# A change to a kernel

A Trainium2 kernel in Tile. Each change is traced through the code before it is run; then its result is given, and at the end why.

## The inputs

From the reference program:

~~~python
D_MODEL = 1024
BATCH = 1
SEQ = 512
DEPTH = 1
N_MEM = 256
XATTN_HEADS = 4
XATTN_HEAD_DIM = D_MODEL // XATTN_HEADS
D_FF = 2816
GLA_HEADS = 4
GLA_DK = 64
GLA_DV = 128
GLA_KEY_W = GLA_HEADS * GLA_DK
GLA_VAL_W = GLA_HEADS * GLA_DV
GATE_RANK = 16
GATE_TAU = 16.0
CHUNK = 64
CONV_W = 512
CONV_K = 3
D_MIX = GLA_VAL_W + CONV_W
EPS = 1e-6
IN_SPLITS = (GLA_KEY_W, GLA_KEY_W, GLA_VAL_W, GLA_VAL_W, GATE_RANK, GATE_RANK,
             CONV_W, CONV_W, CONV_W)
D_IN = sum(IN_SPLITS)
kernel_name = "hybrid_gla_shortconv_macaron_memxattn"
_drawn_inputs = setup_inputs
def setup_inputs(seed: int = 0) -> dict:
    key = jax.random.key(seed)
    ks = iter(jax.random.split(key, 40))
    def dense(shape, fan_in):
        return jax.random.normal(next(ks), shape, jnp.float32) * (fan_in ** -0.5)
    def gain(shape):
        return 1.0 + 0.02 * jax.random.normal(next(ks), shape, jnp.float32)
    def small(shape, scale=0.02, offset=0.0):
        return offset + scale * jax.random.normal(next(ks), shape, jnp.float32)
    L = DEPTH
    return {
        "x": jax.random.normal(next(ks), (BATCH, SEQ, D_MODEL), jnp.float32),
        "mem": jax.random.normal(next(ks), (BATCH, N_MEM, D_MODEL), jnp.float32),
        "ffn1_norm": gain((L, D_MODEL)),
        "ffn1_w_gate": dense((L, D_MODEL, D_FF), D_MODEL),
        "ffn1_w_up": dense((L, D_MODEL, D_FF), D_MODEL),
        "ffn1_w_down": dense((L, D_FF, D_MODEL), D_FF),
        "mix_norm": gain((L, D_MODEL)),
        "w_in": dense((L, D_MODEL, D_IN), D_MODEL),
        "gate_fwd_w": dense((L, GATE_RANK, GLA_KEY_W), GATE_RANK),
        "gate_fwd_b": small((L, GLA_KEY_W), 0.5, 1.0),
        "gate_bwd_w": dense((L, GATE_RANK, GLA_KEY_W), GATE_RANK),
        "gate_bwd_b": small((L, GLA_KEY_W), 0.5, 1.0),
        "gla_norm": gain((L, GLA_VAL_W)),
        "conv_w": dense((L, CONV_K, CONV_W), CONV_K),
        "conv_b": small((L, CONV_W)),
        "w_out": dense((L, D_MIX, D_MODEL), D_MIX),
        "xattn_norm": gain((L, D_MODEL)),
        "mem_norm": gain((L, D_MODEL)),
        "xattn_w_q": dense((L, D_MODEL, D_MODEL), D_MODEL),
        "xattn_w_kv": dense((L, D_MODEL, 2 * D_MODEL), D_MODEL),
        "xattn_w_o": dense((L, D_MODEL, D_MODEL), D_MODEL),
        "ffn2_norm": gain((L, D_MODEL)),
        "ffn2_w_gate": dense((L, D_MODEL, D_FF), D_MODEL),
        "ffn2_w_up": dense((L, D_MODEL, D_FF), D_MODEL),
        "ffn2_w_down": dense((L, D_FF, D_MODEL), D_FF),
        "final_norm": gain((D_MODEL,)),
    }
def setup_inputs(seed=0):
    import zlib
    import numpy as np
    out = dict(_drawn_inputs(seed))
    spreads = {}
    factors = {'ffn1_norm': 4.826,
     'gate_bwd_w': 2.696,
     'gla_norm': 8.0,
     'conv_b': 5.562,
     'xattn_norm': 8.0,
     'mem_norm': 8.0,
     'ffn2_norm': 8.0,
     'final_norm': 2.805}
    for name, (base, spread) in spreads.items():
        noise = np.random.default_rng([zlib.crc32(name.encode()), seed]).standard_normal(out[name].shape)
        drawn = base * np.exp(spread * noise) if base else spread * noise
        out[name] = __import__('jax').numpy.asarray(drawn.astype(out[name].dtype))
    for name, factor in factors.items():
        out[name] = (out[name] * factor).astype(out[name].dtype)
    return out
~~~

## The kernel

This version passes the check below. Lines that stand in the diff are not repeated here, as marked.

~~~python
from contextlib import ExitStack
import concourse.bass as bass
import concourse.tile as tile
from concourse import mybir
from concourse.masks import make_identity
from concourse._compat import with_exitstack
F32 = mybir.dt.float32
F32R = mybir.dt.float32r
I32 = mybir.dt.int32
AF = mybir.ActivationFunctionType
ALU = mybir.AluOpType
AX = mybir.AxisListType
P = 128
T = 512
D = 1024
KD = D // P
DFF = 2816
KF = DFF // P
NM = 256
EPS = 1e-6
H = 4
NCH = 8
@with_exitstack
def layer_kernel(ctx: ExitStack, tc: tile.TileContext, t: dict, outT: bass.AP):
    nc = tc.nc
    const = ctx.enter_context(tc.tile_pool(name="const", bufs=1))
    resid = ctx.enter_context(tc.tile_pool(name="resid", bufs=1))
    wpool = ctx.enter_context(tc.tile_pool(name="wpool", bufs=2))
    act = ctx.enter_context(tc.tile_pool(name="act", bufs=1))
# ... lines 30 to 50 stand in the diff
        nc.tensor.matmul(ps, lhsT=wlo, rhs=xhi, start=False, stop=stop)
    def mm_cols(ps, w, x, ks, first=True, last=True, tok=slice(0, T)):
        whi, wlo = w
        for n, (kw, kx) in enumerate(ks):
# ... lines 55 to 60 stand in the diff
    mhalf = const.tile([P, 4], F32, name="mhalf")
    nc.gpsimd.memset(mhalf, -0.5)
# ... lines 63 to 81 stand in the diff
        nc.scalar.activation(hi, src, AF.Copy)
        nc.vector.tensor_tensor(lo, src, hi.bitcast(F32), ALU.subtract)
    def scaled_split(src, g, hi, lo):
        nc.scalar.activation(hi, src, AF.Copy, scale=g)
# ... lines 86 to 98 stand in the diff
        nc.vector.tensor_tensor(dg.rearrange("p (i c) -> p i c", c=P), ident.unsqueeze(1).broadcast_to([P, n, P]),
                                r.unsqueeze(2).broadcast_to([P, n, P]), ALU.mult)
        ps = bank(f"sp_{name}")[:, 0:n * P]
        nc.tensor.matmul(ps, lhsT=ones, rhs=dg, start=True, stop=True)
        return ps
    class Norm:
# ... lines 105 to 121 stand in the diff
            rstd = tmp.tile([P, T], F32, tag="rstd", name=f"rstd_{self.name}", bufs=1)
# ... lines 123 to 129 stand in the diff
            a = tmp.tile([P, T], F32, tag="fa", name=f"fa_{name}{f}")
            nc.vector.tensor_tensor(a, pg, rstd, ALU.mult)
            s = tmp.tile([P, T], F32, tag="fs", name=f"fs_{name}{f}")
            nc.scalar.activation(s, a, AF.Silu)
            b = tmp.tile([P, T], F32, tag="fb", name=f"fb_{name}{f}")
            nc.vector.tensor_tensor(b, pu, rstd, ALU.mult)
            h = tmp.tile([P, T], F32, tag="fh", name=f"fh_{name}{f}")
            nc.gpsimd.tensor_tensor(h, s, b, ALU.mult)
# ... lines 138 to 189 stand in the diff
    nc.gpsimd.memset(mb, 1.0)
    nc.gpsimd.affine_select(mf, mf, pattern=[[1, P]], compare_op=ALU.is_ge, fill=0.0, base=0, channel_multiplier=-1)
    nc.gpsimd.affine_select(mb, mb, pattern=[[-1, P]], compare_op=ALU.is_ge, fill=0.0, base=0, channel_multiplier=1)
    nc.gpsimd.memset(mf[0:64, 64:128], 0.0)
    nc.gpsimd.memset(mb[64:128, 0:64], 0.0)
    rst = big("rst")
    nc.gpsimd.memset(rst, 1.0)
    nc.gpsimd.memset(rst[0:64, 0:T:64], 0.0)
    nc.gpsimd.memset(rst[64:128, 63:T:64], 0.0)
    zps = bank("zps")
    mm_cols(zps, unit(win["z"], D, "wz"), xs, ALL)
    rtok = nmix.tok()
    q2 = [big(f"q2_{h}") for h in range(H)]
    k2 = [big(f"k2_{h}") for h in range(H)]
    def qk_mm(key, j):
        ps = bank(f"{key}ps{j}")
        mm_cols(ps, unit(win[key][j], D, f"w{key}{j}"), xs, ALL)
        return ps
    def qk_out(dst, ps, j, sc, name):
        s = tmp.tile([P, T], F32, tag="fb", name=f"{name}s{j}")
        nc.vector.scalar_tensor_tensor(s, ps, sc, rstd, ALU.mult, ALU.mult)
        for hh in range(2):
            src = s[hh * 64:(hh + 1) * 64, :]
# ... lines 213 to 218 stand in the diff
    qk_out(q2, qps0, 0, 0.125, "q")
    qk_out(q2, qk_mm("q", 1), 1, 0.125, "q")
    lgs, ts = [], []
    for h in range(H):
        ps = bank(f"gps{h}")
        nc.tensor.matmul(ps, lhsT=gatew[:, h * P:(h + 1) * P], rhs=zs, start=True, stop=True)
        ta = big(f"ta{h}")
        nc.scalar.activation(ta, ps, AF.Abs, bias=headc[:, h:h + 1])
        mn = big(f"mn{h}")
        nc.vector.tensor_scalar(mn, ps, headc[:, h:h + 1], 0.0, ALU.add, ALU.min)
        lgs.append(mn)
# ... lines 230 to 239 stand in the diff
        for kk in range(2):
            k = 2 * j + kk
            c = slice(kk * T, (kk + 1) * T)
            for i in range(4):
                tk = slice(i * P, (i + 1) * P)
                nc.tensor.matmul(vps[i], lhsT=xs[k][0][:, tk], rhs=whi[:, c], start=(k == 0), stop=False)
                nc.tensor.matmul(vps[i], lhsT=xs[k][0][:, tk], rhs=wlo[:, c], start=False, stop=False)
                nc.tensor.matmul(vps[i], lhsT=xs[k][1][:, tk], rhs=whi[:, c], start=False, stop=(k == KD - 1))
    v = []
    for i in range(4):
        vi = big(f"v{i}")
        nc.vector.tensor_scalar_mul(vi, vps[i], rtok[:, i:i + 1])
        v.append(vi)
    qin, kin, kst, dec = [], [], [], []
    for h in range(H):
        nc.vector.tensor_tensor(lgs[h], lgs[h], ts[h], ALU.subtract)
        bc = ts[h]
        nc.vector.tensor_tensor_scan(bc[0:64, :], rst[0:64, :], lgs[h][0:64, :], 0.0, ALU.mult, ALU.add)
        nc.vector.tensor_tensor_scan(bc[64:128, ::-1], rst[64:128, ::-1], lgs[h][64:128, ::-1], 0.0, ALU.mult, ALU.add)
        blh = small.tile([P, NCH], F32, tag="bl", name=f"bl{h}", bufs=4)
        nc.vector.tensor_copy(blh[0:64, :], bc[0:64, 63:T:64])
        nc.vector.tensor_copy(blh[64:128, :], bc[64:128, 0:T:64])
        df = lgs[h]
# ... lines 263 to 269 stand in the diff
        nc.vector.tensor_tensor(kn, k2[h], df, ALU.mult)
        kst.append(kn)
        e1 = df
        nc.scalar.activation(e1, bc, AF.Exp, scale=1.0 / 16.0)
        nc.vector.tensor_tensor(q2[h], q2[h], e1, ALU.mult)
        qin.append(q2[h])
        nc.scalar.activation(bc, bc, AF.Exp, scale=-1.0 / 16.0)
        nc.vector.tensor_tensor(k2[h], k2[h], bc, ALU.mult)
        kin.append(k2[h])
    FW, BW = slice(0, 64), slice(64, 128)
    osn = [None] * H
    def gla(h):
        tp = bank(f"tp{h}")
        for i in range(4):
            nc.tensor.transpose(tp[:, i * P:(i + 1) * P], kst[h][:, i * P:(i + 1) * P], ident)
        kn = big(f"kn{h}")
        nc.scalar.copy(kn, tp)
# ... lines 287 to 292 stand in the diff
        dS = [bank(f"dS{h}{i}") for i in range(2)]
        for n in range(NCH):
            r = slice((n % 2) * 64, (n % 2) * 64 + 64)
            nc.tensor.matmul(dS[n % 2][:, (n // 2) * P:(n // 2 + 1) * P],
                             lhsT=kn[r, (n // 2) * P:(n // 2 + 1) * P], rhs=v[n // 2][r, h * P:(h + 1) * P],
                             start=(n < 2), stop=(n >= NCH - 2), skip_group_check=True)
        def ds(rows, n):
            return dS[n % 2][rows, (n // 2) * P:(n // 2 + 1) * P]
        nc.vector.tensor_copy(S(FW, 1), ds(FW, 0))
        nc.vector.tensor_copy(S(BW, NCH - 2), ds(BW, NCH - 1))
        for s in range(1, NCH - 1):
            nc.vector.scalar_tensor_tensor(S(FW, s + 1), S(FW, s), dec[h][FW, s:s + 1], ds(FW, s), ALU.mult, ALU.add)
# ... lines 305 to 325 stand in the diff
            c = slice(i * P, (i + 1) * P)
            nc.tensor.matmul(ops[:, c], lhsT=v[i][:, h * P:(h + 1) * P], rhs=att[:, c],
                             start=(i == 0), stop=False, skip_group_check=True)
        for n in range(NCH):
            c = slice(n * 64, (n + 1) * 64)
            nc.tensor.matmul(ops[:, c], lhsT=S(slice(0, P), n), rhs=qin[h][:, c],
                             start=False, stop=(n == NCH - 1), skip_group_check=True)
        o = big(f"o{h}")
        nc.vector.tensor_copy(o, ops)
# ... lines 335 to 341 stand in the diff
        osn[h] = o
        yield
    mixed = [None] * KD
    rstd2 = big("rstd2")
    nc.vector.tensor_tensor(rstd2, rstd, rstd, ALU.mult)
    def conv(j):
        cps = bank(f"cps{j}")
        mm_cols(cps, unit(win["c"][j], D, f"wc{j}"), xs, ALL)
        cs = tmp.tile([P, T], F32, tag="fa", name=f"cs{j}")
        nc.vector.tensor_tensor(cs, cps, rstd2, ALU.mult)
        yield
        xps = bank(f"xps{j}")
        mm_cols(xps, unit(win["x"][j], D, f"wx{j}"), xs, ALL)
        u = tmp.tile([P, T], F32, tag="fh", name=f"u{j}")
        nc.vector.tensor_tensor(u, xps, cs, ALU.mult)
        cv = tmp.tile([P, T], F32, tag="fb", name=f"cv{j}")
        nc.scalar.activation(cv, u, AF.Identity, scale=convc[:, j, 1:2], bias=convc[:, j, 3:4])
        nc.vector.scalar_tensor_tensor(cv[:, 1:T], u[:, 0:T - 1], convc[:, j, 0:1], cv[:, 1:T], ALU.mult, ALU.add)
        nc.vector.scalar_tensor_tensor(cv[:, 0:T - 1], u[:, 1:T], convc[:, j, 2:3], cv[:, 0:T - 1], ALU.mult, ALU.add)
        yield
        bps = bank(f"bps{j}")
        mm_cols(bps, unit(win["b"][j], D, f"wb{j}"), xs, ALL)
        bs = tmp.tile([P, T], F32, tag="fs", name=f"bs{j}")
        nc.vector.tensor_tensor(bs, bps, rstd, ALU.mult)
        nc.gpsimd.tensor_tensor(cv, bs, cv, ALU.mult)
        ch, cl = big(f"ch{j}", F32R), big(f"cl{j}", F32R)
# ... lines 368 to 389 stand in the diff
            ps = bank(f"mkps{n}")
            whi, wlo = unit(t["wk"][n], D, f"wk{n}")
            for k in range(KD):
                c = slice(k * P, (k + 1) * P)
                mm3(ps[:, 0:NM], whi[:, c], wlo[:, c], ms[k][:, 0:NM], ms[k][:, NM:2 * NM], k == 0, k == KD - 1)
            kf = tmp.tile([P, T], F32, tag="fa", name=f"mkf{n}")[:, 0:NM]
            nc.vector.tensor_tensor(kf, ps[:, 0:NM], mr, ALU.mult)
            m2 = big(f"mk{n}", F32R)
            split(kf, m2[:, 0:NM], m2[:, NM:2 * NM])
            mk.append(m2)
            yield
    mv = []
    def mem_values():
        mvp = [[bank(f"mvp{i}{c}") for c in range(2)] for i in range(2)]
        for k in range(KD):
            whi, wlo = unit(t["wv"][k], D, f"wmv{k}")
            for i in range(2):
                for c in range(2):
                    cs = slice(c * T, (c + 1) * T)
                    mh, ml = ms[k][:, i * P:(i + 1) * P], ms[k][:, NM + i * P:NM + (i + 1) * P]
                    nc.tensor.matmul(mvp[i][c], lhsT=mh, rhs=whi[:, cs], start=(k == 0), stop=False)
                    nc.tensor.matmul(mvp[i][c], lhsT=mh, rhs=wlo[:, cs], start=False, stop=False)
                    nc.tensor.matmul(mvp[i][c], lhsT=ml, rhs=whi[:, cs], start=False, stop=(k == KD - 1))
            if k < KD - 1:
                yield
        for i in range(2):
            row = []
            for c in range(2):
                vf = tmp.tile([P, T], F32, tag="fb", name=f"mvf{i}{c}")
                nc.vector.tensor_scalar_mul(vf, mvp[i][c], mrt[:, i:i + 1])
                vh, vl = big(f"mvh{i}{c}", F32R), big(f"mvl{i}{c}", F32R)
                split(vf, vh, vl)
                row.append((vh, vl))
            mv.append(row)
        yield
    def silu_r():
        for h in range(H):
            rps = bank(f"rps{h}")
            mm_cols(rps, unit(win["r"][h], D, f"wr{h}"), xs, ALL)
            a = tmp.tile([P, T], F32, tag="fa", name=f"ra{h}")
            nc.vector.tensor_tensor(a, rps, rstd, ALU.mult)
            s = tmp.tile([P, T], F32, tag="fs", name=f"rs{h}")
            nc.scalar.activation(s, a, AF.Silu)
            nc.gpsimd.tensor_tensor(s, s, osn[h], ALU.mult)
            ah, al = big(f"ah{h}", F32R), big(f"al{h}", F32R)
            split(s, ah, al)
            mixed[h] = (ah, al)
            yield
    def chain(gens):
        for g in gens:
            yield from g
    def skewed(gens, lag):
        gens, live, n = list(gens), [], 0
        while gens or live:
            if gens and n % lag == 0:
                live.append(gens.pop(0))
            n += 1
            for g in list(live):
                if next(g, g) is g:
                    live.remove(g)
                else:
# ... lines 451 to 471 stand in the diff
        pass
    def project(w, src, order, nxt, name):
        for d in range(KD):
            ps = bank(f"pp_{name}{d}")
            mm_cols(ps, unit(w[d], D, f"{name}{d}"), src, order)
            nc.vector.tensor_tensor(x[d], ps, x[d], ALU.add)
            nxt.add(d)
    nxa = Norm(GXA, "nxa")
    project(t["wout"], mixed, [(i, (i + 4) % KD) for i in range(KD)], nxa, "wo")
    sc = small.tile([P, 4], F32, tag="sc", name="sc", bufs=1)
    qx = []
    def queries(n):
        ps = bank(f"qxps{n}")
        mm_cols(ps, unit(t["wq"][n], D, f"wq{n}"), xs, ALL)
        qh, ql = big(f"qxh{n}", F32R), big(f"qxl{n}", F32R)
        nc.scalar.activation(qh, ps, AF.Copy)
        nc.vector.tensor_tensor(ql, ps, qh.bitcast(F32), ALU.subtract)
        qx.append((qh, ql))
    p_t = {}
    def scores(h):
        pe2 = [big(f"pe{h}{i}") for i in range(2)]
        p_t[h] = [pe2[i // 2][:, (i % 2) * NM:(i % 2 + 1) * NM] for i in range(4)]
        for i in range(4):
            sp = bank(f"sp{h}{i}")
            tk = slice(i * P, (i + 1) * P)
            for j in range(2):
                n = 2 * h + j
                kh, kl = mk[n][:, 0:NM], mk[n][:, NM:2 * NM]
                nc.tensor.matmul(sp[:, 0:NM], lhsT=qx[n][0][:, tk], rhs=kh, start=(j == 0), stop=False)
                nc.tensor.matmul(sp[:, 0:NM], lhsT=qx[n][0][:, tk], rhs=kl, start=False, stop=False)
                nc.tensor.matmul(sp[:, 0:NM], lhsT=qx[n][1][:, tk], rhs=kh, start=False, stop=(j == 1))
            pe = p_t[h][i]
            mx = small.tile([P, 1], F32, tag="mx", name=f"mx{h}{i}", bufs=4)
            nc.vector.reduce_max(mx, sp[:, 0:NM], AX.X)
            nb = small.tile([P, 1], F32, tag="nb", name=f"nb{h}{i}", bufs=4)
            nc.vector.scalar_tensor_tensor(nb, mx, -1.0, sc[:, i:i + 1], ALU.mult, ALU.mult)
            sm = small.tile([P, 1], F32, tag="sm", name=f"sm{h}{i}", bufs=4)
            nc.scalar.activation(pe, sp[:, 0:NM], AF.Exp, scale=sc[:, i:i + 1], bias=nb, accum_out=sm)
            ri = small.tile([P, 1], F32, tag="ri", name=f"ri{h}{i}", bufs=4)
            nc.vector.reciprocal(ri, sm)
            nc.vector.tensor_scalar_mul(pe, pe, ri)
    pts = {}
    def turn(h):
        pts[h] = []
        for m in range(2):
            tp = bank(f"xtp{h}{m}")
            for i in range(4):
                nc.tensor.transpose(tp[:, i * P:(i + 1) * P], p_t[h][i][:, m * P:(m + 1) * P], ident)
            ph, pl = big(f"pth{h}{m}", F32R), big(f"ptl{h}{m}", F32R)
            nc.scalar.activation(ph, tp, AF.Copy)
            nc.vector.tensor_tensor(pl, tp, ph.bitcast(F32), ALU.subtract)
            pts[h].append((ph, pl))
    xo = []
    def values(h):
        for j in range(2):
            n = 2 * h + j
            op = bank(f"xop{n}")
            for m in range(2):
                cs = slice((n % 4) * P, (n % 4 + 1) * P)
                vh, vl = mv[m][n // 4]
                mm3(op, vh[:, cs], vl[:, cs], pts[h][m][0], pts[h][m][1], m == 0, m == 1)
            oh, ol = big(f"xoh{n}", F32R), big(f"xol{n}", F32R)
            nc.scalar.activation(oh, op, AF.Copy)
# ... lines 535 to 542 stand in the diff
        queries(2 * h + 1)
        turn(h - 1)
        if h > 1:
            values(h - 2)
    scores(H - 1)
    values(H - 2)
    n2 = Norm(G2, "n2")
    early = 2
    wo = []
    for d in range(early):
        wo.append((bank(f"pp_wx{d}"), unit(t["wxo"][d], D, f"wx{d}")))
        mm_cols(wo[d][0], wo[d][1], xo, ALL[:6], True, False)
    turn(H - 1)
    wo.append((bank(f"pp_wx{early}"), unit(t["wxo"][early], D, f"wx{early}")))
    mm_cols(wo[early][0], wo[early][1], xo, ALL[:6], True, False)
    values(H - 1)
    for d in range(KD):
        if d < len(wo):
            ps = wo[d][0]
            mm_cols(ps, wo[d][1], xo, ALL[6:], False, True)
        else:
            ps = bank(f"pp_wx{d}")
# ... lines 565 to 571 stand in the diff
def _rows(w, g):
    k, n = w.shape
    return w.reshape(k // (P * g), g, P, n).transpose(0, 2, 1, 3).reshape(k // (P * g), P, g * n)
def _layout(i):
# ... lines 576 to 582 stand in the diff
        a[f"w{n}gu"] = np.stack([_cols(i[f"{f}_w_gate"][0]), _cols(i[f"{f}_w_up"][0])], axis=1)
        a[f"w{n}d"] = _cols(i[f"{f}_w_down"][0])
    w = i["w_in"][0]
    a["win_q"], a["win_k"] = _cols(w[:, 0:256]), _cols(w[:, 256:512])
    a["win_v"], a["win_r"] = _rows(w[:, 512:1024], 2), _cols(w[:, 1024:1536])
    z = np.zeros((D, P), w.dtype)
    z[:, 0:32] = w[:, 1536:1568]
    a["win_z"] = _cols(z)[0]
    a["win_b"], a["win_c"], a["win_x"] = (_cols(w[:, s:s + 512]) for s in (1568, 2080, 2592))
    gw = np.zeros((32, H, 2, 64), w.dtype)
    gw[0:16, :, 0, :] = i["gate_fwd_w"][0].reshape(16, H, 64)
    gw[16:32, :, 1, :] = i["gate_bwd_w"][0].reshape(16, H, 64)
    a["gatew"] = gw.reshape(32, H * P)
    gb = np.concatenate([i["gate_fwd_b"][0].reshape(H, 64), i["gate_bwd_b"][0].reshape(H, 64)], axis=1)
    a["headc"] = np.concatenate([gb.T, i["gla_norm"][0].reshape(H, P).T], axis=1)
    cv = np.concatenate([i["conv_w"][0], i["conv_b"]], axis=0)
    a["convc"] = cv.reshape(4, 4, P).transpose(2, 1, 0)
    a["wout"] = _cols(i["w_out"][0][np.r_[512:1024, 0:512]])
    a["wq"], a["wxo"] = _cols(i["xattn_w_q"][0]), _cols(i["xattn_w_o"][0])
    a["wk"], a["wv"] = _cols(i["xattn_w_kv"][0][:, :D]), _rows(i["xattn_w_kv"][0][:, D:], 1)
    return {k: np.ascontiguousarray(v) for k, v in a.items()}
def kernel(**inputs):
    import numpy as np
    import concourse.bacc as bacc
    from concourse.bass_utils import run_bass_kernel_spmd
    arrays = _layout({k: np.asarray(v) for k, v in inputs.items()})
    nc = bacc.Bacc("TRN2", target_bir_lowering=False, num_devices=1)
    aps = {n: nc.dram_tensor(f"in_{n}", a.shape, mybir.dt.from_np(a.dtype), kind="ExternalInput").ap()
           for n, a in arrays.items()}
    aps["win"] = {n[4:]: aps[n] for n in arrays if n.startswith("win_")}
    out = nc.dram_tensor("out_T", (D, T), F32, kind="ExternalOutput").ap()
    with tile.TileContext(nc) as tc:
        layer_kernel(tc, aps, out)
    r = run_bass_kernel_spmd(nc, [{f"in_{n}": a for n, a in arrays.items()}], core_ids=[0])
    return np.ascontiguousarray(r.results[0]["out_T"].T)[None]
~~~

## The check

Each version is built for the chip and then run in the instruction-level simulator with its race detector on. The run must end, and the outputs must be finite and agree with the reference within bounds. A version can fail by a data race, a semaphore race, a deadlock, NaN or inf, wrong values, a read of memory that it has not written, or a refusal by the build. The simulator fills memory that was never written with NaN and refuses most reads of bytes that still belong to an earlier tile. Tile gives a tile its slot at its first write; tiles of one tag take their slots in the order in which the code first writes them, while other ready work may be reordered; a deadlock over slots is found when the kernel is built.

## Change 1, to the kernel above

~~~diff
--- before.py
+++ after.py
@@ -30,21 +30,26 @@
     tmp = ctx.enter_context(tc.tile_pool(name="tmp", bufs=2))
     small = ctx.enter_context(tc.tile_pool(name="small", bufs=2))
     psum = ctx.enter_context(tc.tile_pool(name="psum", bufs=8, space=bass.MemoryType.PSUM))
+    def after(later, earlier):
+        tc.add_manual_dep(later.ins, earlier.ins.name,
+                          mybir.DependencyInfo(mybir.DependencyClass.NoSync, mybir.DependencyReason.DATA),
+                          reason="order of the activation tables")
     def bank(name):
         return psum.tile([P, T], F32, tag="bank", name=name)
     def big(name, dt=F32):
         return act.tile([P, T], dt, tag="big", name=name, bufs=44)
-    def unit(src, n, name, pieces=1):
+    def unit(src, n, name):
         raw = wpool.tile([P, n], F32, tag="raw", name=f"raw_{name}", bufs=4)
         hi = wpool.tile([P, n], F32R, tag="whi", name=f"whi_{name}", bufs=3)
         lo = wpool.tile([P, n], F32R, tag="wlo", name=f"wlo_{name}", bufs=3)
-        m = n // pieces
-        for i in range(pieces):
-            c = slice(i * m, (i + 1) * m)
-            nc.sync.dma_start(raw[:, c], src[:, c])
-            nc.scalar.activation(hi[:, c], raw[:, c], AF.Copy)
-            nc.vector.tensor_tensor(lo[:, c], raw[:, c], hi[:, c].bitcast(F32), ALU.subtract)
-        return hi, lo
+        if src is not None:
+            nc.sync.dma_start(raw, src)
+            wsplit(raw, hi, lo, slice(0, n))
+            return hi, lo
+        return raw, hi, lo
+    def wsplit(raw, hi, lo, c):
+        nc.scalar.activation(hi[:, c], raw[:, c], AF.Copy)
+        nc.vector.tensor_tensor(lo[:, c], raw[:, c], hi[:, c].bitcast(F32), ALU.subtract)
     def mm3(ps, whi, wlo, xhi, xlo, start, stop):
         nc.tensor.matmul(ps, lhsT=whi, rhs=xhi, start=start, stop=False)
         nc.tensor.matmul(ps, lhsT=whi, rhs=xlo, start=False, stop=False)
@@ -55,6 +60,12 @@
             c = slice(kw * P, (kw + 1) * P)
             mm3(ps, whi[:, c], wlo[:, c], x[kx][0][:, tok], x[kx][1][:, tok],
                 first and n == 0, last and n == len(ks) - 1)
+            if pend:
+                pend.pop(0)()
+    pend = []
+    def flush():
+        while pend:
+            pend.pop(0)()
     ALL = [(k, k) for k in range(KD)]
     ones = const.tile([P, P], F32, name="ones")
     nc.gpsimd.memset(ones, 1.0)
@@ -63,19 +74,11 @@
     ident = const.tile([P, P], F32, name="ident")
     make_identity(nc, ident)
     gains = const.tile([P, 6, KD], F32, name="gains")
-    nc.scalar.dma_start(gains, t["gains"])
+    headc = const.tile([P, 2 * H], F32, name="headc")
+    convc = const.tile([P, 4, 4], F32, name="convc")
+    gatew = const.tile([32, H * P], F32, name="gatew")
     G1, GMIX, GXA, GMEM, G2, GFIN = range(6)
-    x = []
-    for d in range(KD):
-        xd = resid.tile([P, T], F32, name=f"x{d}")
-        nc.scalar.dma_start(xd, t["xT"][d * P:(d + 1) * P, :])
-        x.append(xd)
-    headc = const.tile([P, 2 * H], F32, name="headc")
-    nc.scalar.dma_start(headc, t["headc"])
-    convc = const.tile([P, 4, 4], F32, name="convc")
-    nc.scalar.dma_start(convc, t["convc"])
-    gatew = const.tile([32, H * P], F32, name="gatew")
-    nc.scalar.dma_start(gatew, t["gatew"])
+    x = [resid.tile([P, T], F32, name=f"x{d}") for d in range(KD)]
     xs = [(resid.tile([P, T], F32R, name=f"xh{d}"), resid.tile([P, T], F32R, name=f"xl{d}"))
           for d in range(KD)]
     def split(src, hi, lo):
@@ -86,13 +89,16 @@
         nc.vector.scalar_tensor_tensor(lo, src, g, hi.bitcast(F32), ALU.mult, ALU.subtract)
     def rstd_tok(sq, n, width, name):
         ps = bank(f"rt_{name}")
-        for i in range(n):
-            nc.tensor.matmul(ps[:, i:i + 1], lhsT=sq[:, i * P:(i + 1) * P], rhs=ones[:, 0:1],
-                             start=(i == 0), stop=(i == n - 1), skip_group_check=True)
-        ms = small.tile([P, n], F32, tag="ms", name=f"ms_{name}")
-        nc.vector.tensor_scalar(ms, ps[:, 0:n], 1.0 / width, EPS, ALU.mult, ALU.add)
         r = small.tile([P, n], F32, tag="rt", name=f"r_{name}", bufs=3)
-        nc.gpsimd.tensor_tensor(r, ms, mhalf[:, 0:n], ALU.pow)
+        def one(i, m):
+            nc.tensor.matmul(ps[:, i:i + 1], lhsT=sq[m][:, i * P:(i + 1) * P], rhs=ones[:, 0:1],
+                             start=(i == 0 and m == 0), stop=(i == n - 1 and m == len(sq) - 1), skip_group_check=True)
+        def rest():
+            ms = small.tile([P, n], F32, tag="ms", name=f"ms_{name}")
+            nc.vector.tensor_scalar(ms, ps[:, 0:n], 1.0 / width, EPS, ALU.mult, ALU.add)
+            nc.gpsimd.tensor_tensor(r, ms, mhalf[:, 0:n], ALU.pow)
+        pend.extend([lambda i=i, m=m: one(i, m) for m in range(len(sq)) for i in range(n)])
+        pend.append(rest)
         return r
     def spread(r, n, name):
         dg = tmp.tile([P, T], F32, tag="sq", name=f"dg_{name}", bufs=2)[:, 0:n * P]
@@ -105,17 +111,21 @@
         def __init__(self, gi, name):
             self.gi, self.name = gi, name
             self.ssq = tmp.tile([P, T], F32, tag="ssq", name=f"ssq_{name}", bufs=1)
-        def add(self, d, tok=slice(0, T)):
+        def scale(self, d):
             if self.gi != GFIN:
                 scaled_split(x[d], gains[:, self.gi, d:d + 1], xs[d][0], xs[d][1])
+        def square(self, d):
             if d == 0:
                 nc.scalar.activation(self.ssq, x[d], AF.Square)
             else:
                 sq = tmp.tile([P, T], F32, tag="sq", name=f"sq_{self.name}{d}", bufs=2)
-                nc.scalar.activation(sq[:, tok], x[d][:, tok], AF.Square)
-                nc.gpsimd.tensor_tensor(self.ssq[:, tok], self.ssq[:, tok], sq[:, tok], ALU.add)
+                nc.scalar.activation(sq, x[d], AF.Square)
+                nc.gpsimd.tensor_tensor(self.ssq, self.ssq, sq, ALU.add)
+        def add(self, d):
+            self.scale(d)
+            self.square(d)
         def tok(self):
-            self.r = rstd_tok(self.ssq, 4, D, self.name)
+            self.r = rstd_tok([self.ssq], 4, D, self.name)
             return self.r
         def rows(self):
             ps = spread(self.r, 4, self.name)
@@ -123,7 +133,24 @@
             nc.scalar.copy(rstd, ps)
             return rstd
     DOWN = ((0, 8), (8, 15), (15, KF))
-    def ffn(wgu, wd, norm, nxt, name, last=False):
+    def first_units(wgu, norm):
+        g, u = unit(None, D, "ga0"), unit(None, D, "ua0")
+        for k in range(0, KD, 2):
+            c = slice(k * P, (k + 2) * P)
+            for d in (k, k + 1):
+                nc.sync.dma_start(x[d], t["xT"][d * P:(d + 1) * P, :])
+                if d == k:
+                    nc.sync.dma_start(g[0][:, c], wgu[0, 0][:, c])
+                else:
+                    nc.sync.dma_start(u[0][:, c], wgu[0, 1][:, c])
+        for k in range(0, KD, 2):
+            c = slice(k * P, (k + 2) * P)
+            norm.scale(k)
+            wsplit(*g, c)
+            wsplit(*u, c)
+            norm.scale(k + 1)
+        return g[1:], u[1:]
+    def ffn(wgu, wd, norm, nxt, name, first=None):
         hs = []
         rstd = None
         def finish(f, pg, pu):
@@ -138,52 +165,94 @@
             hh, hl = big(f"hh_{name}{f}", F32R), big(f"hl_{name}{f}", F32R)
             split(h, hh, hl)
             hs.append((hh, hl))
+        waiting = []
         for f in range(KF):
             pg, pu = bank(f"pg_{name}{f}"), bank(f"pu_{name}{f}")
-            pieces = 4 if f == 0 and name == "a" else 1
-            g = unit(wgu[f, 0], D, f"g{name}{f}", pieces)
-            u = unit(wgu[f, 1], D, f"u{name}{f}", pieces)
-            if pieces > 1:
+            if f == 0 and first is not None:
+                g, u = first
                 for k in range(KD):
                     mm_cols(pg, g, xs, [(k, k)], k == 0, k == KD - 1)
                     mm_cols(pu, u, xs, [(k, k)], k == 0, k == KD - 1)
+                for d in range(KD):
+                    norm.square(d)
             else:
-                mm_cols(pg, g, xs, ALL)
-                mm_cols(pu, u, xs, ALL)
-            if f == 0:
-                norm.tok()
-            if f == 1:
-                rstd = norm.rows()
-                finish(0, *first)
-            if f == 0:
-                first = (pg, pu)
-            else:
-                finish(f, pg, pu)
+                if f == 1:
+                    norm.tok()
+                mm_cols(pg, unit(wgu[f, 0], D, f"g{name}{f}"), xs, ALL)
+                flush()
+                mm_cols(pu, unit(wgu[f, 1], D, f"u{name}{f}"), xs, ALL)
+                if f == 1:
+                    rstd = norm.rows()
+            waiting.append((f, pg, pu))
+            if rstd is not None:
+                for w in waiting:
+                    finish(*w)
+                waiting = []
         for d in range(KD):
             us = [unit(wd[d, :, k0 * P:k1 * P], (k1 - k0) * P, f"d{name}{d}{k0}") for k0, k1 in DOWN]
-            halves = (slice(0, T // 2), slice(T // 2, T)) if last and d == KD - 1 else (slice(0, T),)
-            for tok in halves:
-                ps = bank(f"pd_{name}{d}_{tok.start}")
-                for u, (k0, k1) in zip(us, DOWN):
-                    mm_cols(ps[:, tok], u, hs, [(k - k0, k) for k in range(k0, k1)], k0 == 0, k1 == KF, tok)
-                nc.vector.scalar_tensor_tensor(x[d][:, tok], ps[:, tok], 0.5, x[d][:, tok], ALU.mult, ALU.add)
-                nxt.add(d, tok)
-                if len(halves) > 1:
-                    finale(nxt, tok)
-    def finale(norm, tok):
-        n = (tok.stop - tok.start) // P
-        r = rstd_tok(norm.ssq[:, tok], n, D, f"f{tok.start}")
-        ps = spread(r, n, f"f{tok.start}")
-        for d in range(KD):
-            y = tmp.tile([P, T], F32, tag=("fa", "fb", "fs", "fh")[d % 4], name=f"y{d}_{tok.start}")[:, tok]
-            nc.vector.scalar_tensor_tensor(y, x[d][:, tok], gains[:, GFIN, d:d + 1], ps, ALU.mult, ALU.mult)
-            (nc.sync, nc.scalar)[d % 2].dma_start(outT[d * P:(d + 1) * P, tok], y)
+            if nxt is None and d == KD - 1:
+                finale(us, hs)
+                return
+            ps = bank(f"pd_{name}{d}")
+            for u, (k0, k1) in zip(us, DOWN):
+                mm_cols(ps, u, hs, [(k - k0, k) for k in range(k0, k1)], k0 == 0, k1 == KF)
+            nc.vector.scalar_tensor_tensor(x[d], ps, 0.5, x[d], ALU.mult, ALU.add)
+            (nxt or nf).add(d)
+    def finale(us, hs):
+        d = KD - 1
+        half = T // 2
+        later = []
+        def norm_out(tok, sq):
+            r = rstd_tok([nf.ssq[:, tok], sq], half // P, D, f"f{tok.start}")
+            def out():
+                ps = spread(r, half // P, f"f{tok.start}")
+                for d in range(KD):
+                    y = tmp.tile([P, T], F32, tag=("fa", "fb", "fs", "fh")[d % 4], name=f"y{d}_{tok.start}")[:, tok]
+                    nc.vector.scalar_tensor_tensor(y, x[d][:, tok], gains[:, GFIN, d:d + 1], ps, ALU.mult, ALU.mult)
+                    (nc.sync, nc.scalar)[d % 2].dma_start(outT[d * P:(d + 1) * P, tok], y)
+            return out
+        out = None
+        for i in range(2):
+            tok = slice(i * half, (i + 1) * half)
+            ps = bank(f"pd_f{i}")[:, 0:half]
+            for n, (u, (k0, k1)) in enumerate(zip(us, DOWN)):
+                mm_cols(ps, u, hs, [(k - k0, k) for k in range(k0, k1)], k0 == 0, k1 == KF, tok)
+                if n == 1 and out:
+                    out()
+            nc.vector.scalar_tensor_tensor(x[d][:, tok], ps, 0.5, x[d][:, tok], ALU.mult, ALU.add)
+            sq = tmp.tile([P, T], F32, tag="sq", name=f"sq_f{i}", bufs=2)[:, tok]
+            nc.vector.tensor_tensor(sq, x[d][:, tok], x[d][:, tok], ALU.mult)
+            if i == 0:
+                sq0, tok0 = sq, tok
+                pend.extend([lambda: None] * 6)
+            out = norm_out(tok, sq)
+        flush()
+        out()
+    nc.sync.dma_start(gains, t["gains"])
     n1 = Norm(G1, "n1")
-    for d in range(KD):
-        n1.add(d)
+    first = first_units(t["w1gu"], n1)
     nmix = Norm(GMIX, "nmix")
-    ffn(t["w1gu"], t["w1d"], n1, nmix, "a")
+    ffn(t["w1gu"], t["w1d"], n1, nmix, "a", first)
     win = t["win"]
+    nc.sync.dma_start(headc, t["headc"])
+    nc.sync.dma_start(convc, t["convc"])
+    nc.sync.dma_start(gatew, t["gatew"])
+    mraw = [big(f"mraw{i}") for i in range(KD // 2)]
+    for i in range(KD // 2):
+        nc.sync.dma_start(mraw[i], t["memT"][i])
+    ms = []
+    mssq = tmp.tile([P, T], F32, tag="ssq2", name="mssq", bufs=1)[:, 0:NM]
+    def mem_split(d):
+        raw = mraw[d // 2][:, (d % 2) * NM:(d % 2 + 1) * NM]
+        m2 = big(f"mem{d}", F32R)
+        scaled_split(raw, gains[:, GMEM, d:d + 1], m2[:, 0:NM], m2[:, NM:2 * NM])
+        ms.append(m2)
+        if d == 0:
+            nc.scalar.activation(mssq, raw, AF.Square)
+        else:
+            sq = tmp.tile([P, T], F32, tag="sq", name=f"msq{d}", bufs=2)[:, 0:NM]
+            nc.scalar.activation(sq, raw, AF.Square)
+            nc.gpsimd.tensor_tensor(mssq, mssq, sq, ALU.add)
     mf = const.tile([P, P], F32, name="mf")
     mb = const.tile([P, P], F32, name="mb")
     nc.gpsimd.memset(mf, 1.0)
@@ -213,6 +282,7 @@
             nc.scalar.copy(dst[2 * j + hh][0:64, :], src)
             nc.scalar.copy(dst[2 * j + hh][64:128, :], src)
     qps0 = qk_mm("q", 0)
+    flush()
     rstd = nmix.rows()
     zs = tmp.tile([32, T], F32, tag="fa", name="zs")
     nc.vector.tensor_tensor(zs, zps[0:32, :], rstd[0:32, :], ALU.mult)
@@ -230,10 +300,11 @@
         ts.append(ta)
     for j in range(2):
         qk_out(k2, qk_mm("k", j), j, 1.0, "k")
-    for h in range(H):
-        nc.scalar.activation(ts[h], ts[h], AF.Exp, scale=-1.0)
-    for h in range(H):
-        nc.scalar.activation(ts[h], ts[h], AF.Ln, bias=1.0)
+    exps = [nc.scalar.activation(ts[h], ts[h], AF.Exp, scale=-1.0) for h in range(H)]
+    lns = [nc.scalar.activation(ts[h], ts[h], AF.Ln, bias=1.0) for h in range(H)]
+    for ln in lns:
+        for e in exps:
+            after(ln, e)
     vps = [bank(f"vps{i}") for i in range(4)]
     for j in range(4):
         whi, wlo = unit(win["v"][j], D, f"wv{j}")
@@ -263,7 +334,9 @@
         nc.vector.tensor_tensor(df.rearrange("p (n c) -> p n c", c=64), blh.unsqueeze(2).broadcast_to([P, NCH, 64]),
                                 bc.rearrange("p (n c) -> p n c", c=64), ALU.subtract)
         dh = small.tile([P, NCH], F32, tag="dec", name=f"dec{h}", bufs=4)
-        nc.scalar.activation(dh, blh, AF.Exp, scale=1.0 / 16.0)
+        e = nc.scalar.activation(dh, blh, AF.Exp, scale=1.0 / 16.0)
+        for ln in lns:
+            after(e, ln)
         dec.append(dh)
         nc.scalar.activation(df, df, AF.Exp, scale=1.0 / 16.0)
         kn = big(f"kst{h}")
@@ -287,6 +360,8 @@
         Sh = [big(f"S{h}{i}") for i in range(2)]
         def S(rows, n):
             return Sh[n // 4][rows, (n % 4) * P:(n % 4 + 1) * P]
+        att = big(f"att{h}")
+        nc.gpsimd.memset(att, 0.0)
         nc.gpsimd.memset(S(FW, 0), 0.0)
         nc.gpsimd.memset(S(BW, NCH - 1), 0.0)
         yield
@@ -305,21 +380,20 @@
             n = NCH - 1 - s
             nc.vector.scalar_tensor_tensor(S(BW, n - 1), S(BW, n), dec[h][BW, n:n + 1], ds(BW, n), ALU.mult, ALU.add)
         yield
-        att = big(f"att{h}")
-        attb = big(f"attb{h}")
-        nc.gpsimd.memset(att, 0.0)
-        nc.gpsimd.memset(attb, 0.0)
         aps = [bank(f"ap{h}{half}") for half in range(2)]
         for i in range(4):
             c = slice(i * P, (i + 1) * P)
             for half, r in enumerate((FW, BW)):
                 nc.tensor.matmul(aps[half][:, c], lhsT=kin[h][r, c], rhs=qin[h][r, c],
                                  start=(i == 0), stop=(i == 3), skip_group_check=True)
-        for ap, dst, mask in ((aps[0], att, mf), (aps[1], attb, mb)):
-            nc.vector.copy_predicated(dst.rearrange("p (i c) -> p i c", c=P),
+        def put(mask, src):
+            nc.vector.copy_predicated(att.rearrange("p (i c) -> p i c", c=P),
                                       mask.bitcast(I32).unsqueeze(1).broadcast_to([P, 4, P]),
-                                      ap.rearrange("p (i c) -> p i c", c=P))
-        nc.gpsimd.tensor_tensor(att, att, attb, ALU.add)
+                                      src.rearrange("p (i c) -> p i c", c=P))
+        put(mb, aps[1])
+        both = big(f"both{h}")
+        nc.vector.tensor_tensor(both, aps[0], att, ALU.add)
+        put(mf, both)
         yield
         ops = bank(f"ops{h}")
         for i in range(4):
@@ -335,7 +409,7 @@
         sq = big(f"osq{h}")
         nc.scalar.activation(sq, ops, AF.Square)
         yield
-        r = rstd_tok(sq, 4, P, f"o{h}")
+        r = rstd_tok([sq], 4, P, f"o{h}")
         yield
         ps = spread(r, 4, f"o{h}")
         nc.vector.scalar_tensor_tensor(o, o, headc[:, H + h:H + h + 1], ps, ALU.mult, ALU.mult)
@@ -368,22 +442,6 @@
         split(cv, ch, cl)
         mixed[4 + j] = (ch, cl)
         yield
-    ms = []
-    def mem_load():
-        mssq = tmp.tile([P, T], F32, tag="ssq", name="mssq", bufs=1)[:, 0:NM]
-        for d in range(KD):
-            raw = tmp.tile([P, T], F32, tag="fs", name=f"mraw{d}")[:, 0:NM]
-            nc.scalar.dma_start(raw, t["memT"][d * P:(d + 1) * P, :])
-            m2 = big(f"mem{d}", F32R)
-            scaled_split(raw, gains[:, GMEM, d:d + 1], m2[:, 0:NM], m2[:, NM:2 * NM])
-            ms.append(m2)
-            if d == 0:
-                nc.scalar.activation(mssq, raw, AF.Square)
-            else:
-                sq = tmp.tile([P, T], F32, tag="sq", name=f"msq{d}", bufs=2)[:, 0:NM]
-                nc.scalar.activation(sq, raw, AF.Square)
-                nc.gpsimd.tensor_tensor(mssq, mssq, sq, ALU.add)
-        return mssq
     mk = []
     def mem_keys():
         for n in range(KD):
@@ -451,21 +509,23 @@
                     yield
     steps = skewed([gla(h) for h in range(H)], 3)
     convs = chain(conv(j) for j in range(4))
-    for _ in range(3):
+    for d in range(4):
         next(convs)
-    mssq = mem_load()
-    for _ in convs:
+        mem_split(d)
+    for d, _ in enumerate(convs):
         next(steps, None)
-    mrt = rstd_tok(mssq, 2, D, "mem")
+        if d < 4:
+            mem_split(4 + d)
+    mrt = rstd_tok([mssq], 2, D, "mem")
     keys = mem_keys()
-    mps = None
     mr = big("mr")[:, 0:NM]
     next(steps, None)
+    flush()
     nc.scalar.copy(mr, spread(mrt, 2, "mem"))
     for _ in keys:
         next(steps, None)
     for _ in steps:
-        pass
+        flush()
     for _ in silu_r():
         pass
     for _ in mem_values():
@@ -535,8 +595,9 @@
             nc.vector.tensor_tensor(ol, op, oh.bitcast(F32), ALU.subtract)
             xo.append((oh, ol))
     queries(0)
-    nc.vector.tensor_scalar_mul(sc, nxa.tok(), 1.0 / 16.0)
+    rx = nxa.tok()
     queries(1)
+    nc.vector.tensor_scalar_mul(sc, rx, 1.0 / 16.0)
     for h in range(1, H):
         queries(2 * h)
         scores(h - 1)
@@ -565,7 +626,8 @@
             mm_cols(ps, unit(t["wxo"][d], D, f"wx{d}"), xo, ALL)
         nc.vector.tensor_tensor(x[d], ps, x[d], ALU.add)
         n2.add(d)
-    ffn(t["w2gu"], t["w2d"], n2, Norm(GFIN, "nf"), "b", last=True)
+    nf = Norm(GFIN, "nf")
+    ffn(t["w2gu"], t["w2d"], n2, None, "b")
 def _cols(w):
     k, n = w.shape
     return w.reshape(k // P, P, n // P, P).transpose(2, 1, 0, 3).reshape(n // P, P, k)
@@ -576,7 +638,7 @@
     import numpy as np
     a = {}
     a["xT"] = i["x"][0].T
-    a["memT"] = i["mem"][0].T
+    a["memT"] = i["mem"][0].T.reshape(KD // 2, 2, P, NM).transpose(0, 2, 1, 3).reshape(KD // 2, P, 2 * NM)
     g = [i["ffn1_norm"][0], i["mix_norm"][0], i["xattn_norm"][0], i["mem_norm"][0], i["ffn2_norm"][0], i["final_norm"]]
     a["gains"] = np.stack(g).reshape(6, KD, P).transpose(2, 0, 1)
     for n, f in (("1", "ffn1"), ("2", "ffn2")):
~~~

### Trace

1. The hunks in order.
 - Helpers: `after` adds NoSync edges, `unit` loses `pieces` and gains `src=None`, and `wsplit` is new.
 - `mm_cols` pops one closure of `pend` per k; `flush` empties it.
 - Loads of gains, x, headc, convc and gatew move to `nc.sync`.
 - `rstd_tok` takes a list, and now only queues its matmuls, the `ms` step and the `pow` that writes `r`.
 - `Norm` splits into `scale` and `square`.
 - `first_units` is new; `ffn` and `finale` are rewritten (tags `sq`, `fa`, `fb`, `fs`, `fh`, bank).
 - memT goes through four `mraw` tiles (tag big), with the new tag `ssq2`.
 - `flush()` is added before `nmix.rows()`, and Exp/Ln get edges.
 - In `gla`, `att` moves forward and `attb` becomes `both`.
 - The driver loops of conv and steps change; `sc` is computed after `queries(1)`.
 - `nf` replaces the `last` flag, and the host layout of memT changes.

2. `first_units`: at k=0, columns 0:256 of g and u are loaded along with x0 and x1. At k=6, columns 768:1024 with x6 and x7. The second loop runs `norm.scale(k)`, `wsplit` on both, then `norm.scale(k + 1)`. Every column 0:1024 of raw, hi and lo is written, and so is each xs[d]. The `g[1:]` pair is (hi, lo), as `mm_cols` unpacks it. The gains DMA is issued earlier, and Tile makes the scales wait for it. Every reader has a writer.

3. `ffn`, "a": f=0 runs the matmuls, then `square(0..7)` writes n1.ssq. At f=1, `norm.tok()` queues 4+1 closures; the 8 k of the gate product pop all five, then `flush()`. Only then does `norm.rows()` read `self.r`. Banks live by then: pg0, pu0, pg1, rt, pu1, sp, which is six of 8. For "b" the same order holds. `nmix.ssq` shares the single `ssq` slot with n1, but is first written in the down loop, after n1's read at f=1.

4. Space: the tag `ssq2` adds 2 KiB. Large terms: big 44 × 2048 = 90112; raw, whi, wlo 10 × 4096 = 40960; x and xs 24 × 2048 = 49152; tmp 13 × 2048 = 26624 (fa, fb, fs, fh at 2 each, sq 2, ssq, ssq2, rstd). Together 206848. Const: ones, ident, mf, mb 2048, gatew 2048, gains 192, headc 32, convc 64, mhalf 32, which makes 4416. Small: 30 slots of 32 B = 960. Total 212224 against about 208 KiB, about 212,800. It fits with about 600 B to spare; the Trainium skill's SBUF page gives the 208 only as approximate.

5. Mixer start: `nmix.tok()` queues five closures, `qk_mm("q", 0)` pops them in its 8 trips, and `flush()` follows before `nmix.rows()`. `rtok` is read later, by the v scaling. Closed by that `flush()`.

6. Memory layout: `memT.reshape(4, 2, P, NM).transpose(0, 2, 1, 3)` gives mraw[i] rows p with block 2i in columns 0:256 and 2i+1 in 256:512. `mem_split(d)` reads `(d % 2) * NM` of `mraw[d // 2]`; d=5 gives the second half of mraw[2]. That matches.

7. `att`: after `put(mb, aps[1])`, att holds bwd on mb and zero elsewhere. `both = aps[0] + att` has one PSUM input. `put(mf, both)` writes fwd + bwd where mf holds, while elsewhere att keeps the bwd part. On the diagonal both masks hold and the sum is right. The result equals the old sum.

8. Is every `r` from the deferred `rstd_tok` written before its `spread`? In `gla(h)` the calls are `r = rstd_tok([sq], 4, P, f"o{h}")`, `yield`, `ps = spread(r, 4, f"o{h}")`, with no flush inside. So whoever drives the generator must run `mm_cols` or `flush` in between. Segments of gla per yield: s1 transposes, s2 dS and states, s3 att, s4 ops and sq, s5 `rstd_tok`, s6 `spread`.

9. `skewed(..., 3)` adds a generator every third round and yields after each single advance. Order of advances: 1 g0s1, 2 g0s2, 3 g0s3, 4 g0s4, 5 g1s1, 6 g0s5, 7 g1s2, 8 g0s6, 9 g1s3, 10 g1s4, 11 g2s1, 12 g1s5, 13 g2s2, 14 g1s6, 15 g2s3, 16 g2s4, 17 g3s1, 18 g2s5, 19 g3s2, 20 g2s6, then g3s3 to g3s6 as 21 to 24.

10. The drivers: each conv has three yields, 12 in all; four are taken first, and eight remain. The conv loop makes advances 1 to 8, each preceded by an `mm_cols` of 8 trips. Head 0 queues at advance 6, the conv before advance 7 pops its five closures, and `spread` comes at 8. Head 0 is sound.

11. Then `rstd_tok([mssq], 2, D, "mem")` queues three closures, advance 9 runs, `flush()` empties the queue, and `spread(mrt, 2, "mem")` reads a written `mrt`. Sound too.

12. `for _ in keys: next(steps, None)` makes advances 10 to 17, each after one trip of `mem_keys`. Does `mem_keys` pop anything? Its products are `mm3(ps[:, 0:NM], whi[:, c], wlo[:, c], ms[k]..., k == 0, k == KD - 1)`, called directly. The pop `if pend: pend.pop(0)()` sits in `mm_cols`, after its `mm3`; `mm3` is three matmuls only, and `unit`, `split` and `wsplit` hold no pop.
 Keys n=2 ends with advance 12: g1 queues four `one` closures and `rest`, so `pend` has length 5. Keys n=3, advance 13: g2s2, plain `nc.tensor.matmul` and Vector work; `pend` stays at 5. Keys n=4, advance 14: `spread(r, 4, "o1")` is issued.

13. At that moment nothing has written `r_o1`: its only writer is `nc.gpsimd.tensor_tensor(r, ms, mhalf[:, 0:n], ALU.pow)` in `rest`, still queued. `spread` passes `r.unsqueeze(2).broadcast_to(...)` to the Vector multiply. The queue is next emptied by the `flush()` in `for _ in steps`, after advance 18. So the program order is a read of r_o1 and, some advances later, its first write. Tile orders accesses by their trace order, so it cannot move the write ahead. Since the slot comes with the first write, the read hits a tile holding nothing of its own.

14. Remaining places. For heads 2 and 3 the loop body `flush()` runs after advances 18 and 23, before the spreads at 20 and 24; sound. `queries(1)` pops `nxa.tok()` before `sc`. `finale`: six empty closures + 4 + 1 = 11, against 8 + 7 chances to pop before `out()` at n=1; the second half flushes. `nf` is bound before ffn "b" uses it. Slots of tag big near advance 17 sum to about 40 of 44, so no cycle over slots is seen.

15. Weighing: one fault, certain on every schedule, is head 1's `spread` reading `r_o1` before its `rest` closure is called, because `mem_keys` drives `mm3` and not `mm_cols`. The simulator should report a read of unwritten tile memory. A NaN label or a slot deadlock at the build are less likely forms of the same fault. The thin space margin of step 4 is the other small doubt. The forecast is a failure by an unwritten read.

Verdict before the run: it reads memory that it has not written, or goes out of bounds (chance of passing: 4 in 100).

### Result

The version read memory that it had not written, or went out of bounds.

~~~text
RuntimeError: Attempt to read data for sbuf tensor r_o1_3770 (id: 585) accessed memory that's potentially conflicting with
  - r_nmix_2605 (line 92, id: 404)
~~~

## Trying a fix

Steps 12 and 13 found it: the message's r_o1_3770 (id 585) is head 1's unwritten `r`. The bytes belong to r_nmix_2605 (line 92, id 404), also tag `rt`. `mem_keys` must run queued closures before advance 14; a pop per k there keeps the deferral.

~~~diff
--- before.py
+++ after.py
@@ -451,4 +451,6 @@
                 c = slice(k * P, (k + 1) * P)
                 mm3(ps[:, 0:NM], whi[:, c], wlo[:, c], ms[k][:, 0:NM], ms[k][:, NM:2 * NM], k == 0, k == KD - 1)
+                if pend:
+                    pend.pop(0)()
             kf = tmp.tile([P, T], F32, tag="fa", name=f"mkf{n}")[:, 0:NM]
             nc.vector.tensor_tensor(kf, ps[:, 0:NM], mr, ALU.mult)
~~~

Keys n=3 makes eight pops for the five closures queued at advance 12, so r_o1 is written before the spread at advance 14. The rt_o1 matmuls fall between products of mkps3 but go to another bank. No tile is added, so space is unchanged; the order of first writes moves slightly. A fault later in the mixer, attention or `finale` could still show, as the first run stopped before them. Chance of passing: 88 in 100.

The patched version passed the check.

The pass confirms that draining the queue inside `mem_keys` closes the fault and that outputs agree; the patched version was not run on a chip. It cures: `rest` now runs before head 1's `spread`. The forecast's "makes eight pops" is false: keys n=3 offers eight chances and five closures are popped. Nothing of the deferral is given up, but safety still rests on the drivers' counts; a `flush()` at the head of `spread` would guard the readers that go through `spread`, but not those that read `r` directly, such as the step that computes `sc` from `rx`.

## Why change 1 failed

The deciding rule, from the code: a deferred writer must be called before the reader is issued, because Tile orders accesses as they are traced and cannot move a later write ahead of a read. Before the change, `rstd_tok` issued the `pow` itself, so every later `spread` followed its writer.

A chip (not run) would be harmed: no instruction before this read produces head 1's value, so the multiply takes old bytes, likely those of an earlier norm's tile, and scales head 1 wrongly.

The trace in hindsight. The forecast was right, by the real cause; steps 12 and 13 decided it. Recounted, the 24 advances, the 11 closures against 15 chances to pop in `finale`, and the 212224 bytes against about 212,800 hold. Step 14's "about 40 of 44" was an estimate without a printed sum. The first result reached a simulated read, so the build had found no slot deadlock and no lack of space; that settles the doubts of steps 4 and 14 for that version. Its outputs stayed open until the patched version passed the check, which showed no second fault behind the first.

To carry over. When a change defers a tile's writer into a queue drained by certain helpers, count for each reader, generator advance by advance, whether the draining calls between queueing and read pop enough closures to reach its writer; loops that call the inner helper directly do not drain unless they pop the queue themselves.
